# A change to a kernel

A Trainium2 kernel in raw Bass. Each change is traced through the code before it is run; then its result is given, and at the end why.

## The inputs

From the reference program:

~~~python
D_MODEL = 1024
BATCH = 1
SEQ = 128
DEPTH = 2
DEC_BATCH = 1
DEC_SEQ = 512
PAST_LEN = 128
GRID_W = 64
ROPE_BASE = 10000.0
EPS = 1e-6
Q_BLOCK = 128
DA_HEADS = 4
DA_DH = 64
DA_OUT = DA_HEADS * 2 * DA_DH
MLA_HEADS = 8
MLA_Q_RANK = 256
MLA_KV_RANK = 128
MLA_NOPE = 64
MLA_ROPE = 32
MLA_V = 64
MLA_OUT = MLA_HEADS * MLA_V
SWA_HEADS = 8
SWA_KV_HEADS = 2
SWA_DH = 64
WINDOW = 128
W_BLOCK = 128
SWA_OUT = SWA_HEADS * SWA_DH
IN_SIZES = (DA_OUT, DA_OUT, DA_OUT, MLA_Q_RANK, MLA_KV_RANK, MLA_ROPE,
            SWA_HEADS * SWA_DH, SWA_KV_HEADS * SWA_DH, SWA_KV_HEADS * SWA_DH)
IN_COLS = 3 * DA_OUT + MLA_Q_RANK + MLA_KV_RANK + MLA_ROPE + SWA_HEADS * SWA_DH + 2 * SWA_KV_HEADS * SWA_DH
N_EXPERTS = 16
EXPERT_FF = 1024
CAPACITY_FACTOR = 2
kernel_name = 'hybrid_flow_prefix_diffmla_swa_ec'
~~~

The reference program's inputs, by name, type and shape:

~~~text
x_prompt: float32 [1, 128, 1024]
x_sample: float32 [1, 512, 1024]
cache_da_k: float32 [1, 2, 128, 4, 128]
cache_da_v: float32 [1, 2, 128, 4, 128]
cache_mla_ckv: float32 [1, 2, 128, 128]
cache_mla_krope: float32 [1, 2, 128, 32]
cache_swa_k: float32 [1, 2, 128, 2, 64]
cache_swa_v: float32 [1, 2, 128, 2, 64]
c: float32 [1, 1024]
c_ctx: float32 [1024]
w_ada: float32 [2, 1024, 6144]
b_ada: float32 [2, 6144]
norm1: float32 [2, 1024]
norm2: float32 [2, 1024]
w_in: float32 [2, 1024, 2720]
da_lq1: float32 [2, 64]
da_lk1: float32 [2, 64]
da_lq2: float32 [2, 64]
da_lk2: float32 [2, 64]
da_subln: float32 [2, 128]
mla_q_norm: float32 [2, 256]
mla_w_qb: float32 [2, 256, 768]
mla_kv_norm: float32 [2, 128]
mla_w_kvb: float32 [2, 128, 1024]
swa_sink: float32 [2, 8]
w_gate: float32 [2, 1024, 3072]
w_br_da: float32 [2, 512, 1024]
w_br_mla: float32 [2, 512, 1024]
w_br_swa: float32 [2, 512, 1024]
w_o: float32 [2, 1024, 1024]
w_router: float32 [2, 1024, 16]
w_ff1: float32 [2, 16, 1024, 1024]
w_ff3: float32 [2, 16, 1024, 1024]
w_ff2: float32 [2, 16, 1024, 1024]
final_norm: float32 [1024]
~~~

## The kernel

This version passes the check below. Parts that the changes do not touch are left out, as marked.

~~~python
import math
from contextlib import ExitStack
import numpy as np
import concourse.bass as bass
from concourse import mybir
FP32 = mybir.dt.float32
FP32R = mybir.dt.float32r
ALU = mybir.AluOpType
ACT = mybir.ActivationFunctionType
AX = mybir.AxisListType
P = 128
D = 1024
KT = D // P
DEPTH = 2
NLAT, NPR, NCTX = 512, 128, 128
# ... lines 16 to 18 left out
LT = NLAT // P
# ... lines 20 to 34 left out
NE, FF = 16, 1024
CAP_L, CAP_P = 2 * NLAT // NE, 2 * NPR // NE
CAP = CAP_L + CAP_P
PAIRS = NE // 2
SLOTS_P = NE * CAP_P
NEG = -1.0e30
RING = 6
HALF = 4
# ... lines 43 to 117 left out
PAIR_CHUNKS = 2 * 12
# ... lines 119 to 122 left out
def _turns(parts):
    at, out = 0, {}
    for name, n in parts:
        out[name] = at
# ... lines 127 to 133 stand in the diff
    ("mla_heads", MLA_N + 3 * MH), ("mla_out", 16), ("sw_q", 4), ("sw_k", 1), ("sw_rot", 5), ("sw_v", TT),
    ("sw_s", SW_N), ("sw_out", 16), ("o", 8), ("norm2", 1), ("router", 1), ("gather_p", 2),
    ("pairs", 0)])
MM["combine_p"] = _mm_dense + PAIRS * PAIR_MM
# ... lines 138 to 140 left out
TR, _t_dense = _turns([
    ("cols", 1), ("ada", 1), ("da_ctx", 1), ("da_new", 1), ("da", DA_N + TT), ("mla_ctx", 1), ("mla_new", 1),
    ("mla", MLA_N + TT), ("sw_ctx", 1), ("sw_new", 1), ("sw", SW_N + TT), ("h_tok", TT), ("aff", 1),
    ("pos", 1), ("hot_p", 1), ("pairs", 0)])
T_LAYER = _t_dense + PAIRS * PAIR_T
OO, _o_dense = _turns([("da", DA_N), ("mla", MLA_N), ("sw", SW_N), ("pairs", 0)])
# ... lines 147 to 149 left out
AF0, AF1, BF0, BF1, AO, BO = range(6)
UNITS = 2
SPLITS = 4
UK = HALF // UNITS
# ... lines 154 to 160 stand in the diff
    h, t = divmod(i, TT)
    return MM["mla_heads"] + 3 + h * (TT + 3) + t + (3 if t >= 2 and h < MH - 1 else 0)
def mla_prep(h):
# ... lines 164 to 188 left out
def build(nc, a):
    ctx = ExitStack()
    with ctx:
        place = {}
        def sb(name, shape):
            cols_ = int(np.prod(shape[1:]))
            t = nc.alloc_sbuf_tensor_at(name, shape, FP32, offset=arena_at + place["end"])
            place[name] = arena_at + place["end"]
            place["end"] += (cols_ * 4 + 31) // 32 * 32
            assert place["end"] <= ARENA * 4, place["end"]
            return t
        def rounded(name, host, at, shape):
            return nc.alloc_sbuf_tensor_at(name, shape, FP32R, offset=place[host] + 4 * at)
        ARENA = 53184
        arena_at = (nc.sbuf_base + 31) // 32 * 32
        ctx.enter_context(nc.sbuf_tensor("arena", [P, ARENA], FP32))
        place["end"] = 0
        def sem(name):
            return ctx.enter_context(nc.semaphore(name))
        ring = [sb(f"ring{i}", [P, HALF, 512]) for i in range(RING)]
# ... lines 209 to 212 left out
        SCRATCH = 15872
        scratch = sb("scratch", [P, SCRATCH])
        pt = sb("pt", [P, 2, T])
        tmp = [sb(f"tmp{i}", [P, T]) for i in range(3)]
        rstd = tmp_r = sb("rstd", [P, T])
        const = sb("const", [P, CONST_COLS])
        rows = sb("rows", [NROWS, P])
# ... lines 220 to 226 stand in the diff
        ctx_in = sb("ctx_in", [P, 352])
        new_out = sb("new_out", [P, 512])
        stat = sb("stat", [P, 64])
        wr = sb("wr", [P, KT, NE])
        pos_t = sb("pos_t", [P, TT, NE])
        aff = sb("aff", [P, TT, NE])
        def c_(name, rows_=slice(0, P)):
# ... lines 234 to 238 left out
        def view(at, *shape):
            n = int(np.prod(shape))
            assert at + n <= SCRATCH, (at, shape)
            v = scratch[:, at:at + n]
            if len(shape) == 1:
                return v
            if len(shape) == 2:
                return v.rearrange("p (a b) -> p a b", b=shape[1])
            return v.rearrange("p (a b c) -> p a b c", b=shape[1], c=shape[2])
        ident = c_("ident")
        ones = c_("ones")
        da_q, da_k = view(0, 4, T), view(2560, 4, KEYS)
# ... lines 251 to 257 stand in the diff
        ml_k = [view(6400 + i * KEYS, KEYS) for i in range(2)]
        ml_otok = view(7936, TT, 512)
        ml_p = [view(10496 + i * T, T) for i in range(2)]
        ml_o = view(2048, 4, T)
        sw_q, sw_kraw = view(0, 4, T), view(2560, KEYS)
        sw_k = view(3328, 2, KEYS)
# ... lines 264 to 270 stand in the diff
        w_hi = [rounded(f"w_hi{i}", "h", i * UK * 512, [P, UK, 512]) for i in range(SPLITS)]
        x_hi = [rounded("xa_hi", "scratch", 6144, [P, KT, CAP]), rounded("xb_hi", "scratch", 7424, [P, KT, P])]
        x_lo = [rounded("xa_lo", "scratch", 6784, [P, KT, CAP]), rounded("xb_lo", "scratch", 8448, [P, KT, P])]
# ... lines 274 to 284 stand in the diff
        ROWS_OF = (CAP, P)
        LAT_OF = (slice(0, CAP_L), slice(P - CAP_L, P))
        PR_OF = (slice(CAP_L, CAP), slice(0, CAP_P))
        aff_e, work_e, mask_e = view(9472, T), view(10112, T), view(10752, T)
        cum_e = view(11392, T)
        ones_e, top8 = view(12032, T), view(12672, 8)
        mm = [ctx.enter_context(nc.psum_tensor(f"mm{i}", [P, 1024], FP32)) for i in range(2)]
        tp = ctx.enter_context(nc.psum_tensor("tp", [P, 1024], FP32))
        oo = [ctx.enter_context(nc.psum_tensor(f"oo{i}", [P, 512], FP32)) for i in range(2)]
        slot_in = [sem(f"slot{i}_in") for i in range(RING)]
        chunks_free = sem("chunks_free")
        mm_full = [sem(f"mm{i}_full") for i in range(2)]
        mm_empty = [sem(f"mm{i}_empty") for i in range(2)]
        t_full, t_empty = sem("t_full"), sem("t_empty")
        o_full = [sem(f"o{i}_full") for i in range(2)]
        o_empty = [sem(f"o{i}_empty") for i in range(2)]
        const_in, x_in = sem("const_in"), sem("x_in")
        small_in, ctx_kin, ctx_vin, sw_vin, wr_in = (sem("small_in"), sem("ctx_kin"), sem("ctx_vin"),
                                                     sem("sw_vin"), sem("wr_in"))
        small_free, layer_free = sem("small_free"), sem("layer_free")
        cols_ready, silu_e, silu_ready, mod_ready = (sem("cols_ready"), sem("silu_e"), sem("silu_ready"),
                                                     sem("mod_ready"))
        lam_e, lam_e_done = sem("lam_e"), sem("lam_e_done")
        sq_ready, sq_used, var_ready, r0_ready = sem("sq_ready"), sem("sq_used"), sem("var_ready"), sem("r0_ready")
        scaled, h_ready = sem("scaled"), sem("h_ready")
        da_roped, da_kctx_sent, nm_ready, p_mixed = (sem("da_roped"), sem("da_ctx_done"), sem("nm_ready"),
                                                     sem("p_mixed"))
        new_ready, new_sent, v_sent = sem("new_ready"), sem("new_sent"), sem("v_sent")
        ss_ready, o_ready = sem("ss_ready"), sem("o_ready")
        rs_ln, rs_done = sem("rs_ln"), sem("rs_done")
        e_ready, merged_ready = sem("e_ready"), sem("merged_ready")
        c_normed, kr_ready, mq_roped = sem("c_normed"), sem("kr_ready"), sem("mq_roped")
        sw_kready, sw_roped = sem("sw_kready"), sem("sw_roped")
        sink_in, sink_e = sem("sink_in"), sem("sink_e")
        x_ready = sem("x_ready")
        lg_ready, lg_e, aff_ready, pos_ready = sem("lg_ready"), sem("lg_e"), sem("aff_ready"), sem("pos_ready")
        hotp_ready, hot_ready, hotw_ready = sem("hotp_ready"), sem("hot_ready"), sem("hotw_ready")
        xhi_ready, xe_ready = sem("xhi_ready"), sem("xe_ready")
# ... lines 323 to 328 stand in the diff
            n = l * MM_USES[j % 2] + j // 2 + 1
            return n if e is None else n + e * (PAIR_MM // 2)
        def t_count(l, j, e):
# ... lines 332 to 336 left out
        def wait_mm_full(eng, l, j, e=None):
            eng.wait_ge(mm_full[j % 2], mm_count(l, j, e))
        def wait_mm_empty(eng, l, j, e=None):
            eng.wait_ge(mm_empty[j % 2], mm_count(l, j, e))
        def wait_mm_read(eng, l, j, e=None):
            eng.wait_ge(mm_empty[j % 2], mm_count(l, j, e) + 1)
        def wait_t_full(eng, l, j, e=None):
            eng.wait_ge(t_full, t_count(l, j, e))
        def wait_t_empty(eng, l, j, e=None):
            eng.wait_ge(t_empty, t_count(l, j, e))
        def wait_t_read(eng, l, j, e=None):
            eng.wait_ge(t_empty, t_count(l, j, e) + 1)
        def wait_o_full(eng, l, j, e=None):
            eng.wait_ge(o_full[j % 2], o_count(l, j, e))
        def wait_o_empty(eng, l, j, e=None):
            eng.wait_ge(o_empty[j % 2], o_count(l, j, e))
        def chunk_use(l, i, e=None):
# ... lines 354 to 359 stand in the diff
            sp.dma_start(const[:, :], a["const"]).then_inc(const_in, 16)
            sp.dma_start(tok[:, 0:LT, :], a["x_sample"][0].rearrange("(t p) c -> p t c", p=P)).then_inc(x_in, 16)
            sp.dma_start(tok[:, PRT, :], a["x_prompt"][0]).then_inc(x_in, 16)
# ... lines 363 to 378 left out
            with sp.Fori(0, DEPTH) as l:
# ... lines 380 to 414 left out
                with sp.Fori(0, PAIRS) as e:
# ... lines 416 to 418 left out
                    for half, blocks in ((0, hidden), (1, hidden), (0, out), (1, out)):
                        for w, c0 in blocks:
                            for k0 in (0, HALF):
                                sp.wait_ge(chunks_free, l * LAYER_CHUNKS + e * PAIR_CHUNKS + (i + 1))
                                sp.dma_start(ring[i % RING][:, :, :],
                                             a[w][l, 2 * e + half, k0 * P:(k0 + HALF) * P, c0:c0 + 512]
                                             .rearrange("(k p) c -> p k c", p=P)).then_inc(slot_in[i % RING], 16)
                                i += 1
            sp.wait_ge(y_ready, 2)
            sp.dma_start(a["y_sample"][0].rearrange("(t p) c -> p t c", p=P), tok[:, 0:LT, :]).then_inc(y_sent, 16)
            sp.dma_start(a["y_prompt"][0], tok[:, PRT, :]).then_inc(y_sent, 16)
            sp.wait_ge(y_sent, 32)
            sp.wait_ge(new_sent, DEPTH * NEW_STORES * 16)
            sp.wait_ge(v_sent, DEPTH * 2 * 16)
        @block.gpsimd
# ... lines 434 to 448 stand in the diff
                consumed(MM["da_out"] + 7, 3)
                consumed(MM["da_out"] + 15, 3)
                consumed(MM["mla_in"] + 3, 2)
                consumed(mla_prep(MH - 1) + 2, 2)
# ... lines 453 to 455 left out
                consumed(MM["sw_v"] + TT - 1, 2)
                consumed(MM["sw_out"] + 7, 3)
                consumed(MM["sw_out"] + 15, 3)
                consumed(MM["o"] + 3, 2)
# ... lines 460 to 466 stand in the diff
            pe.wait_ge(const_in, 16)
            pe.wait_ge(x_in, 32)
            for t in range(TT):
                pe.wait_ge(t_empty, t + 1)
                for k in range(KT):
                    last = pe.transpose(tp[:, k * P:(k + 1) * P], tok[:, t, k * P:(k + 1) * P], ident)
                last.then_inc(t_full, 1)
# ... lines 474 to 479 left out
            def norm_sum(l, turn, sq0, used0, tiles):
                wait_mm_empty(pe, l, turn)
# ... lines 482 to 487 left out
            def wait_chunks(l, i, n, e=None):
                for c in range(i, i + n):
                    pe.wait_ge(slot_in[c % RING], 16 * chunk_use(l, c, e))
            def weight(i, k, c0, c1):
                return ring[(i + k // HALF) % RING][:, k % HALF, c0:c1]
            def branch_out(l, chunk, turn, o_t):
                for m in range(KT):
# ... lines 495 to 497 left out
                    m0 = (m % 4) * P
# ... lines 499 to 535 left out
            def turn_outputs(l, j, o_tok, ready, n):
# ... lines 537 to 540 left out
                last.then_inc(t_full, 1)
# ... lines 542 to 551 left out
            with pe.Fori(0, DEPTH) as l:
                pe.wait_ge(small_in, l * SMALL_LOADS * 16 + SMALL_LOADS * 16)
                wait_t_empty(pe, l, TR["cols"])
                pe.transpose(tp[:, 0:NROWS], rows[:, :], ident[0:NROWS, 0:NROWS]).then_inc(t_full, 1)
# ... lines 556 to 567 stand in the diff
                pe.sem_inc(pe_waited, 1)
                for m in range(48):
                    last = pe.transpose(tp[:, 2 * m:2 * m + 2], ada_row[0:2, m * P:(m + 1) * P], ident[0:2, 0:2])
                last.then_inc(t_full, 1)
                norm_sum(l, MM["norm1"], 0, 0, KT)
                pe.wait_ge(ctx_kin, l * 64 + 64)
                wait_t_empty(pe, l, TR["da_ctx"])
                for m in range(4):
                    last = pe.transpose(tp[:, m * P:(m + 1) * P], da_ctx[:, m * P:(m + 1) * P], ident)
                last.then_inc(t_full, 1)
                pe.wait_ge(h_ready, l * 2 + 1)
                c = FIRST["in"]
                for name, cc in (("da_q", c), ("da_k", c + 2)):
                    wait_chunks(l, cc, 2)
                    for m in range(4):
                        j = MM[name] + m
                        wait_mm_empty(pe, l, j)
                        product(mm[j % 2], lambda k: weight(cc, k, m * P, (m + 1) * P), lambda k: h[:, k, :], KT)\
                            .then_inc(mm_full[j % 2], 1)
# ... lines 587 to 808 left out
                for g in range(2):
# ... lines 810 to 815 left out
                    last.then_inc(mm_full[j % 2], 1)
# ... lines 817 to 820 left out
                last.then_inc(t_full, 1)
                def gather(turn, g, e, of):
                    if g == 0:
                        pe.wait_ge(hot_ready, l * PAIRS + of + 1)
                    wait_mm_empty(pe, l, turn, e)
                    for k in range(4):
                        for t in range(LT):
                            last = pe.matmul(mm[turn % 2][:, k * P:(k + 1) * P],
                                             tok[:, t, (4 * g + k) * P:(4 * g + k + 1) * P],
# ... lines 830 to 843 stand in the diff
                    j = job_turn(q, last_pair)
                    out = mm[j % 2]
# ... lines 846 to 852 stand in the diff
                            for i, (a_, b_) in enumerate(((hi, w_lo), (lo, w_hi), (hi, w_hi))):
                                last = pe.matmul(out[0:rows_, bank:bank + 512], a_[:, k, 0:rows_],
                                                 b_[n % SPLITS][:, kk, :], start=(k == 0 and i == 0),
                                                 stop=(k == KT - 1 and i == 2))
                        last.then_inc(mm_full[j % 2] if c == JOB_UNITS - 1 else w_used, 1)
                def turn_hidden(q, turn, e):
                    half, n = q // 2, q % 2
                    rows_ = ROWS_OF[half]
                    pe.wait_ge(hid_ready, (l * PAIRS + e) * 4 + (q + 1))
                    wait_t_empty(pe, l, turn, e)
                    for k in range(4):
# ... lines 864 to 875 stand in the diff
                    job(BF1, e, last_pair)
                    wait_t_read(pe, l, t0 + 1, e)
                    job(AO, e, last_pair)
                    turn_hidden(BF0, t0 + 2, e)
                    if not last_pair:
                        gather(m0 + G0, 0, e, e + 1)
                    turn_hidden(BF1, t0 + 3, e)
                    if not last_pair:
# ... lines 884 to 907 stand in the diff
                for k in range(KT):
                    for g in range(2):
                        last = pe.matmul(mm[j % 2][:, k * P:(k + 1) * P], ye_ptok[:, g, k * P:(k + 1) * P],
                                         hotw_pt[:, g, :], start=(g == 0), stop=(g == 1))
                last.then_inc(mm_full[j % 2], 1)
            norm_sum(DEPTH, 0, 0, 0, KT)
            pe.wait_ge(h_ready, DEPTH * 2 + 1)
            for t in range(TT):
# ... lines 916 to 918 left out
                last.then_inc(t_full, 1)
        @block.scalar
        def _(act):
            def copy(out, in_, scale=1.0):
                return act.activation(out, in_, ACT.Copy, scale=scale)
# ... lines 924 to 939 left out
            def gates(l, turn):
                for m in range(KT):
# ... lines 942 to 945 left out
                    act.activation(tmp[m % 2][:, :], mm[j % 2][:, 0:T], ACT.Exp, scale=-1.0).then_inc(mm_empty[j % 2], 1)
            def exps(l, i0, i, j, out, width, sum_at):
                act.wait_ge(nm_ready, l * NM_LAYER + (i0 + i + 1))
                wait_mm_full(act, l, j)
                act.activation(out, mm[j % 2][:, 0:width], ACT.Exp, bias=stat[:, sum_at:sum_at + 1],
                               accum_out=stat[:, sum_at + 16:sum_at + 17])
            with act.Fori(0, DEPTH) as l:
                act.wait_ge(cols_ready, l + 1)
                lo, hi = ROWS["c"][0], ROWS["c_ctx"][1]
# ... lines 955 to 961 stand in the diff
                act.wait_ge(x_ready, l * 2 + 1)
                squares(l, KT, 0, 0, lambda k: x[:, k, :])
                first_rstd(l, 0)
                shifts(l, 0, 0)
                wait_t_full(act, l, TR["da_ctx"])
                copy(da_k[:, :, NLAT:T], tp[:, 0:512].rearrange("p (m t) -> p m t", m=4)).then_inc(t_empty, 1)
                for m in range(4):
                    j = MM["da_q"] + m
                    wait_mm_full(act, l, j)
                    copy(da_q[:, m, :], mm[j % 2][:, 0:T], DH ** -0.5).then_inc(mm_empty[j % 2], 1)
                for m in range(4):
# ... lines 973 to 975 left out
                    copy(da_k[:, m, T:KEYS], mm[j % 2][:, NLAT:T]).then_inc(mm_empty[j % 2], 1)
                for t in range(TT):
                    j = MM["da_v"] + t
                    wait_mm_full(act, l, j)
                    copy(da_v[:, t if t < LT else PRT + 1, :], mm[j % 2][:, 0:512]).then_inc(mm_empty[j % 2], 1)
# ... lines 981 to 993 left out
                def keep_squares(i):
                    o = OO["da"] + i
                    wait_o_full(act, l, o)
                    act.activation(rstd[:, 0:P], oo[o % 2][:, 0:P], ACT.Square,
                                   accum_out=stat[:, 32 + i % 8:33 + i % 8])
# ... lines 999 to 1136 left out
                for t in range(TT):
                    wait_t_full(act, l, TR["h_tok"] + t)
                    copy(tok[:, t, :], tp[:, :]).then_inc(t_empty, 1)
                for g in range(2):
                    j = MM["gather_p"] + g
                    wait_mm_full(act, l, j)
                    copy(xe_p[:, 4 * g:4 * g + 4, :],
                         mm[j % 2][:, :].rearrange("p (k s) -> p k s", k=4)).then_inc(mm_empty[j % 2], 1)
                wait_t_full(act, l, TR["hot_p"])
                copy(hotw_pt.rearrange("p g s -> p (g s)"), tp[:, 0:2 * P]).then_inc(t_empty, 1)
                def hi_of_chunk(n, e, last_pair=False):
                    i = N_DENSE + n
                    for u in range(UNITS):
                        m = UNITS * n + u
                        p = m - SPLITS
                        if p >= 0:
# ... lines 1153 to 1159 stand in the diff
                            .then_inc(w_hi_ready, 1)
                def hi_of_tokens(turn, g, e):
                    wait_mm_full(act, l, turn, e)
                    v = mm[turn % 2][:, 0:512].rearrange("p (k s) -> p k s", k=4)
                    copy(x_hi[0][:, 4 * g:4 * g + 4, LAT_OF[0]], v[:, :, 0:CAP_L])
                    copy(x_hi[1][:, 4 * g:4 * g + 4, LAT_OF[1]], v[:, :, CAP_L:]).then_inc(xhi_ready, 1)
# ... lines 1166 to 1170 left out
                def silu(q, e, last_pair):
                    j = job_turn(q, last_pair)
                    rows_ = ROWS_OF[q // 2]
# ... lines 1174 to 1176 left out
                def hi_of_hidden(q, turn, e):
                    rows_ = ROWS_OF[q // 2]
                    n = q % 2
                    wait_t_full(act, l, turn, e)
                    copy(hid_hi[:, 4 * n:4 * n + 4, 0:rows_],
                         tp[:, 0:512].rearrange("p (k s) -> p k s", k=4)[:, :, 0:rows_]).then_inc(hid_hi_ready, 1)
                def outputs(q, e, last_pair):
                    half = q - AO
                    j = job_turn(q, last_pair)
                    wait_mm_full(act, l, j, e)
# ... lines 1187 to 1208 stand in the diff
                        if n == 17:
                            silu(BF1, e, last_pair)
                        if n == 21:
                            outputs(AO, e, last_pair)
                            hi_of_hidden(BF0, t0 + 2, e)
                            if not last_pair:
                                hi_of_tokens(m0 + G0, 0, e)
                            hi_of_hidden(BF1, t0 + 3, e)
# ... lines 1217 to 1234 stand in the diff
                act.wait_ge(ye_stored, 32 * PAIRS * l + (32 * PAIRS + 32))
                act.dma_start(ye_ptok, a["ye_pr"].rearrange("e s c -> (e s) c").rearrange("(g p) c -> p g c", p=P))\
                    .then_inc(ye_back, 16)
# ... lines 1238 to 1240 left out
            for t in range(TT):
                wait_t_full(act, DEPTH, t)
                copy(tok[:, t, :], tp[:, :]).then_inc(t_empty, 1)
            act.drain()
            act.sem_inc(y_ready, 2)
        @block.vector
        def _(dve):
            def tt(out, in0, in1, op):
                return dve.tensor_tensor(out, in0, in1, op)
            def ts(out, in0, s1, op0, s2=None, op1=None):
                if op1 is None:
                    return dve.tensor_scalar(out, in0, s1, None, op0)
                return dve.tensor_scalar(out, in0, s1, s2, op0, op1)
            def stt(out, in0, s, in1, op0, op1):
                return dve.scalar_tensor_tensor(out=out, in0=in0, scalar=s, in1=in1, op0=op0, op1=op1)
# ... lines 1256 to 1304 left out
            def turn_probs(l, j, i, n):
                wait_t_full(dve, l, j)
                dve.tensor_copy(pt[:, i % 2, 0:n * P], tp[:, 0:n * P]).then_inc(t_empty, 1)
            for t in range(TT):
                dve.wait_ge(t_full, t + 1)
                dve.tensor_copy(x[:, :, t * P:(t + 1) * P],
                                tp[:, :].rearrange("p (k t) -> p k t", k=KT)).then_inc(t_empty, 1)
            dve.memset(ctx_in[:, :], 0.0)
            dve.drain()
            dve.sem_inc(x_ready, 1)
            dve.sem_inc(layer_free, 1)
            with dve.Fori(0, DEPTH) as l:
                wait_t_full(dve, l, TR["cols"])
                dve.tensor_copy(cols[:, :], tp[:, 0:NROWS])
                dve.drain()
                dve.sem_inc(t_empty, 1)
                dve.sem_inc(cols_ready, 1)
                dve.wait_ge(silu_e, l + 1)
                ts(silu_t[:, :], silu_t[:, :], 1.0, ALU.add)
                dve.drain()
                dve.reciprocal(silu_t[:, :], silu_t[:, :])
# ... lines 1326 to 1333 stand in the diff
                dve.tensor_reduce(lam[:, 0:2], bc[:, 0:4 * DH].rearrange("p (g d) -> p g d", g=2)[:, :, 0:DH],
                                  AX.X, ALU.add).then_inc(lam_e, 1)
                dve.wait_ge(lam_e_done, l + 1)
                tt(lam[:, 4:5], lam[:, 3:4], lam[:, 2:3], ALU.subtract)
# ... lines 1338 to 1343 stand in the diff
                   cols[:, b0:b0 + 48].unsqueeze(2).to_broadcast([P, 48, 2]), ALU.add).then_inc(t_empty, 1)
                dve.drain()
                for n, name in enumerate(("norm1", "norm2")):
# ... lines 1347 to 1554 left out
                def f(v):
                    return v.bitcast(FP32)
                def select(of):
                    for half in range(2):
                        last = tt(hot[:, :, half, :], c_("iota").unsqueeze(1).to_broadcast([P, LT, CAP_L]),
                                  pos_t[:, 0:LT, bass.ds(2 * of + half, 1)].to_broadcast([P, LT, CAP_L]),
                                  ALU.is_equal)
                    last.then_inc(hot_ready, 1)
                def weigh(of):
                    for half in range(2):
# ... lines 1565 to 1577 stand in the diff
                    for half in range(2):
                        cs = LAT_OF[half]
                        last = tt(x_lo[half][:, 4 * g:4 * g + 4, cs], v[:, :, half * CAP_L:(half + 1) * CAP_L],
                                  f(x_hi[half][:, 4 * g:4 * g + 4, cs]), ALU.subtract)
                    last.then_inc(mm_empty[turn % 2], 1)
                def lo_of_prompt(of):
                    dve.wait_ge(xhi_ready, (l * PAIRS + of) * 3 + 3)
# ... lines 1585 to 1589 left out
                    dve.sem_inc(xe_ready, 1)
                def hidden(q, e, last_pair):
                    j = job_turn(q, last_pair)
                    rows_ = ROWS_OF[q // 2]
                    n = q % 2
                    dve.wait_ge(silu_out, (l * PAIRS + e) * 4 + (q + 1))
                    tt(hid[0:rows_, n * 512:(n + 1) * 512], mm[j % 2][0:rows_, 512:1024], tmp[n][0:rows_, 0:512],
                       ALU.mult).then_inc(mm_empty[j % 2], 1)
                    dve.drain()
                    dve.sem_inc(hid_ready, 1)
                def lo_of_hidden(q, e):
                    rows_ = ROWS_OF[q // 2]
                    n = q % 2
                    dve.wait_ge(hid_hi_ready, (l * PAIRS + e) * 4 + (q + 1))
# ... lines 1604 to 1628 stand in the diff
                            lo_of_hidden(BF1, e)
# ... lines 1630 to 1641 stand in the diff
                lo_of_chunk(0, 0)
                lo_of_chunk(1, 0)
# ... lines 1644 to 1652 stand in the diff
                    stt(x[:, k, NLAT:T], mm[j % 2][:, k * P:(k + 1) * P], mod[:, 40 + k, 1:2], x[:, k, NLAT:T],
                        ALU.mult, ALU.add)
                dve.drain()
                for s in (mm_empty[j % 2], x_ready, small_free, layer_free):
                    dve.sem_inc(s, 1)
# ... lines 1658 to 1687 left out
~~~

## The check

Each version is built for the chip and then run in the instruction-level simulator with its race detector on. The run must end, and the outputs must be finite and agree with the reference within bounds. A version can fail by a data race, a semaphore race, a deadlock, NaN or inf, wrong values, a read of memory that it has not written, or a refusal by the build. The simulator fills memory that was never written with NaN and refuses most reads of bytes that still belong to an earlier tile. The race detector takes semaphore waits and drains, with what follows from them, as order. Queue order serves between TensorE's matmuls and transposes, except in the row-tile case below; on another engine it does not order a compute instruction's write after an earlier compute instruction's read, whatever the distance. It also counts as data races, when nothing orders them, two engines on one PSUM bank and 32-partition quadrant, reads included; two matmuls from different row tiles of one tiling mode into one bank and quadrant; and two Pool instructions in which different Q7 cores both read or both write the same 16 partitions, the cores being counted from each operand's start partition. A wait on an engine's compute instruction covers its earlier compute instructions. Most reads of SBUF or PSUM bytes last written under another tensor's name are refused, padding included.

## Change 1, to the kernel above

~~~diff
--- before.py
+++ after.py
@@ -127,7 +127,7 @@
         at += n
     return out, at
 DA_N, SW_N, MLA_N = TT * DA_H, TT * SW_H, TT * MH
-PAIR_MM, PAIR_T, PAIR_O = 8, 5, 8
+PAIR_MM, PAIR_T, PAIR_O = 8, 4, 8
 MM, _mm_dense = _turns([
     ("ada", 12), ("norm1", 1), ("da_q", 4), ("da_k", 4), ("da_rot", 8), ("da_v", TT), ("da_s", 2 * DA_N),
     ("da_out", 16), ("mla_in", 4), ("mla_norm", 2), ("kr_rot", 1), ("mla_v", KEY_TILES),
@@ -154,7 +154,12 @@
 PAIR_UNITS = PAIR_CHUNKS * UNITS
 JOB_UNITS = 4 * UNITS
 USED_PAIR = PAIR_UNITS - 6
+ADA_JOB = 2 * UNITS
+ADA_UNITS = 12 * ADA_JOB
+LAYER_UNITS = ADA_UNITS + PAIRS * PAIR_UNITS
+LAYER_USED = ADA_UNITS - 12 + PAIRS * USED_PAIR
 G0, G1 = 5, 6
+COMBINE_AT = JOB_UNITS // 2
 def job_turn(q, last):
     return MM["pairs"] + 2 + (q if q < BO else (5 if last else 7))
 def mla_s(i):
@@ -220,7 +225,9 @@
         cols = sb("cols", [P, NROWS])
         mod = sb("mod", [P, 48, 2])
         gain = sb("gain", [P, 2, KT, 2])
-        silu_c = sb("silu_c", [P, KT, 2])
+        sb("silu_c", [P, 2, KT, 2])
+        c_hi = nc.alloc_sbuf_tensor_at("c_hi", [P, KT, 2], FP32R, offset=place["silu_c"])
+        c_lo = nc.alloc_sbuf_tensor_at("c_lo", [P, KT, 2], FP32R, offset=place["silu_c"] + 8 * KT)
         silu_t = sb("silu_t", [P, 2 * KT])
         bc = sb("bc", [P, 4 * DH + SW_H + 2])
         lam = sb("lam", [P, 8])
@@ -251,7 +258,7 @@
         da_v = view(5632, KEY_TILES, 512)
         da_o = view(8704, 2, 512)
         da_p = [[view(9728 + (2 * i + m) * T, T) for m in range(2)] for i in range(2)]
-        da_ctx = view(9728, 512)
+        da_ctx = view(0, 512)
         cq, ckv = view(0, 2, T), view(1280, KEYS)
         ml_v = view(2048, KEY_TILES, 512)
         ml_q = [view(5120 + i * T, T) for i in range(2)]
@@ -264,7 +271,7 @@
         sw_v = view(4864, KEY_TILES, SW_KV * DH)
         sw_o = view(5632, 2, 512)
         sw_p = [view(6656 + i * 512, 512) for i in range(2)]
-        ada_row = view(0, 6 * D)
+        ada_row = view(9728, 6 * D)
         xe_p = view(0, KT, SLOTS_P)
         ye_ptok = view(0, 2, D)
         w_lo = [rounded(f"w_lo{i}", "scratch", 2048 + i * UK * 512, [P, UK, 512]) for i in range(SPLITS)]
@@ -274,11 +281,13 @@
         hid = view(9472, FF)
         hid_hi = rounded("hid_hi", "h", 2 * CHUNK, [P, KT, P])
         hid_lo = rounded("hid_lo", "scratch", 10496, [P, KT, P])
-        ye = view(11520, D)
+        ye_hi = rounded("ye_hi", "scratch", 11520, [P, D])
+        ye_lo = rounded("ye_lo", "tmp0", 0, [P, D])
         ye_pr = view(12544, D)
         hot = view(13568, LT, 2, CAP_L)
         hotw = view(14080, LT, 2, CAP_L)
-        hotw_t = view(14592, NLAT)
+        hot_t = rounded("hot_t", "scratch", 14592, [P, NLAT])
+        aff_slot = stat[:, 63:64]
         hot_p = view(15104, NE, CAP_P)
         hotw_p = view(15360, NE, CAP_P)
         hotw_pt = view(15616, 2, P)
@@ -323,6 +332,7 @@
         w_hi_ready, w_ready, w_used = sem("w_hi_ready"), sem("w_ready"), sem("w_used")
         silu_out, hid_ready, hid_hi_ready = sem("silu_out"), sem("hid_ready"), sem("hid_hi_ready")
         ye_stored, ye_back, ye_done = sem("ye_stored"), sem("ye_back"), sem("ye_done")
+        ye_hi_ready, aff_slot_ready = sem("ye_hi_ready"), sem("aff_slot_ready")
         y_ready, y_sent = sem("y_ready"), sem("y_sent")
         pe_waited = sem("pe_waited")
         def mm_count(l, j, e):
@@ -354,6 +364,14 @@
             before = LAYER_CHUNKS // RING + (1 if i % RING < LAYER_CHUNKS % RING else 0)
             n = l * before + i // RING + 1
             return n if e is None else n + e * (PAIR_CHUNKS // RING)
+        def pair_part(l, e, m):
+            return l * LAYER_UNITS + e * PAIR_UNITS + (ADA_UNITS + m + 1)
+        def pair_used(l, e, p):
+            return l * LAYER_USED + e * USED_PAIR + (ADA_UNITS - 12 + p - p // JOB_UNITS + 1)
+        def ada_part(l, m):
+            return l * LAYER_UNITS + (m + 1)
+        def ada_used(l, p):
+            return l * LAYER_USED + (p - p // ADA_JOB + 1)
         block = ctx.enter_context(nc.Block())
         @block.sync
         def _(sp):
@@ -434,15 +452,16 @@
         def _(pool):
             pool.sem_inc(chunks_free, RING)
             pool.sem_inc(small_free, 1)
-            for s in (*mm_empty, t_empty, *o_empty, w_used):
+            for s in (*mm_empty, t_empty, *o_empty):
                 pool.sem_inc(s, 1)
             pool.sem_inc(ye_stored, 32)
             with pool.Fori(0, DEPTH) as l:
                 def consumed(turn, n, e=None):
                     wait_mm_full(pool, l, turn, e)
                     pool.sem_inc(chunks_free, n)
-                for b in range(12):
-                    consumed(MM["ada"] + b, 2)
+                for n in range(24):
+                    pool.wait_ge(w_ready, ada_part(l, n * UNITS + UNITS - 1))
+                    pool.sem_inc(chunks_free, 1)
                 consumed(MM["da_q"] + 3, 2)
                 consumed(MM["da_k"] + 3, 2)
                 consumed(MM["da_v"] + TT - 1, 2)
@@ -460,7 +479,7 @@
                 consumed(MM["o"] + 7, 2)
                 with pool.Fori(0, PAIRS) as e:
                     for n in range(PAIR_CHUNKS):
-                        pool.wait_ge(w_ready, (l * PAIRS + e) * PAIR_UNITS + (n + 1) * UNITS)
+                        pool.wait_ge(w_ready, pair_part(l, e, n * UNITS + UNITS - 1))
                         pool.sem_inc(chunks_free, 1)
         @block.tensor
         def _(pe):
@@ -556,12 +575,16 @@
                 pe.wait_ge(silu_ready, l + 1)
                 for b in range(12):
                     j = MM["ada"] + b
-                    wait_chunks(l, 2 * b, 2)
                     wait_mm_empty(pe, l, j)
-                    for k in range(KT):
-                        last = pe.matmul(mm[j % 2][0:2, 0:512], silu_c[:, k, :], weight(2 * b, k, 0, 512),
-                                         start=(k == 0), stop=(k == KT - 1))
-                    last.then_inc(mm_full[j % 2], 1)
+                    for c in range(ADA_JOB):
+                        m = ADA_JOB * b + c
+                        pe.wait_ge(w_ready, ada_part(l, m))
+                        for kk in range(UK):
+                            k = c * UK + kk
+                            for i, (a_, b_) in enumerate(((c_hi, w_lo), (c_lo, w_hi), (c_hi, w_hi))):
+                                last = pe.matmul(mm[j % 2][0:2, 0:512], a_[:, k, :], b_[m % SPLITS][:, kk, :],
+                                                 start=(k == 0 and i == 0), stop=(k == KT - 1 and i == 2))
+                        last.then_inc(mm_full[j % 2] if c == ADA_JOB - 1 else w_used, 1)
                 wait_mm_read(pe, l, MM["ada"] + 10)
                 wait_mm_read(pe, l, MM["ada"] + 11)
                 wait_t_empty(pe, l, TR["ada"])
@@ -830,14 +853,16 @@
                                              hot[:, t, :, :].rearrange("p a s -> p (a s)"),
                                              start=(t == 0), stop=(t == LT - 1))
                     last.then_inc(mm_full[turn % 2], 1)
-                def turn_hot(turn, e, of):
-                    pe.wait_ge(hotw_ready, l * PAIRS + of + 1)
-                    wait_t_empty(pe, l, turn, e)
-                    for t in range(LT):
-                        last = pe.transpose(tp[:, t * P:(t + 1) * P], hotw[:, t, :, :].rearrange("p a s -> p (a s)"),
-                                            ident)
-                    last.then_inc(t_full, 1)
-                def job(q, e, last_pair):
+                def combine(k, of):
+                    if k == 0:
+                        pe.wait_ge(ye_done, l * PAIRS + of + 1)
+                    j = OO["pairs"] + k
+                    wait_o_empty(pe, l, j, of)
+                    for i, y in enumerate((ye_lo, ye_hi)):
+                        last = pe.matmul(oo[j % 2][:, :], y[:, k * P:(k + 1) * P], hot_t[:, :],
+                                         start=(i == 0), stop=(i == 1))
+                    last.then_inc(o_full[j % 2], 1)
+                def job(q, e, last_pair, before=None):
                     half = q % 2 if q >= AO else q // 2
                     rows_ = ROWS_OF[half]
                     hi, lo = (hid_hi, hid_lo) if q >= AO else (x_hi[half], x_lo[half])
@@ -846,7 +871,9 @@
                     wait_mm_empty(pe, l, j, e)
                     for c in range(JOB_UNITS):
                         n = JOB_UNITS * q + c
-                        pe.wait_ge(w_ready, (l * PAIRS + e) * PAIR_UNITS + (n + 1))
+                        if before is not None and COMBINE_AT <= n < COMBINE_AT + KT:
+                            combine(n - COMBINE_AT, before)
+                        pe.wait_ge(w_ready, pair_part(l, e, n))
                         bank = (c // (2 * UNITS)) * 512
                         for kk in range(UK):
                             k = (c % (2 * UNITS)) * UK + kk
@@ -864,12 +891,17 @@
                         last = pe.transpose(tp[:, k * P:k * P + rows_],
                                             hid[0:rows_, (4 * n + k) * P:(4 * n + k + 1) * P],
                                             ident[0:rows_, 0:rows_])
+                    if q == AF0:
+                        pe.wait_ge(hotw_ready, l * PAIRS + e + 1)
+                        for t in range(LT):
+                            last = pe.transpose(tp[:, (LT + t) * P:(LT + t + 1) * P],
+                                                hotw[:, t, :, :].rearrange("p a s -> p (a s)"), ident)
                     last.then_inc(t_full, 1)
-                def pair(e, last_pair=False):
-                    m0, t0 = MM["pairs"] + 2, TR["pairs"] + 1
+                def pair(e, before=None, last_pair=False):
+                    m0, t0 = MM["pairs"] + 2, TR["pairs"]
                     pe.wait_ge(xe_ready, l * PAIRS + e + 1)
-                    job(AF0, e, last_pair)
-                    job(AF1, e, last_pair)
+                    job(AF0, e, last_pair, before)
+                    job(AF1, e, last_pair, before)
                     turn_hidden(AF0, t0, e)
                     job(BF0, e, last_pair)
                     turn_hidden(AF1, t0 + 1, e)
@@ -884,24 +916,14 @@
                         gather(m0 + G1, 1, e, e + 1)
                     wait_t_read(pe, l, t0 + 3, e)
                     job(BO, e, last_pair)
-                    pe.wait_ge(ye_done, l * PAIRS + e + 1)
-                    if last_pair:
-                        wait_t_read(pe, l, TR["pairs"] + 5, e - 1)
-                    for k in range(KT):
-                        j = OO["pairs"] + k
-                        wait_o_empty(pe, l, j, e)
-                        pe.matmul(oo[j % 2][:, :], ye[:, k * P:(k + 1) * P], hotw_t, start=True, stop=True)\
-                            .then_inc(o_full[j % 2], 1)
-                    if not last_pair:
-                        turn_hot(t0 + 4, e, e + 1)
                 gather(MM["pairs"], 0, None, 0)
                 gather(MM["pairs"] + 1, 1, None, 0)
-                turn_hot(TR["pairs"], None, 0)
-                wait_t_read(pe, l, TR["pairs"])
-                pe.sem_inc(pe_waited, 1)
-                with pe.Fori(0, PAIRS - 1) as e:
-                    pair(e)
-                pair(PAIRS - 1, True)
+                pair(0)
+                with pe.Fori(1, PAIRS - 1) as e:
+                    pair(e, e - 1)
+                pair(PAIRS - 1, PAIRS - 2, True)
+                for k in range(KT):
+                    combine(k, PAIRS - 1)
                 pe.wait_ge(ye_back, l * 16 + 16)
                 j = MM["combine_p"]
                 wait_mm_empty(pe, l, j)
@@ -955,7 +977,23 @@
                 act.activation(silu_t[:, :], cols[:, lo:hi], ACT.Exp, scale=-1.0).then_inc(silu_e, 1)
                 act.wait_ge(lam_e, l + 1)
                 act.activation(lam[:, 2:4], lam[:, 0:2], ACT.Exp).then_inc(lam_e_done, 1)
+                def hi_of_ada(b):
+                    for m in range(ADA_JOB * b, ADA_JOB * (b + 1)):
+                        p = m - SPLITS
+                        if p >= 0:
+                            if p % ADA_JOB == ADA_JOB - 1:
+                                wait_mm_full(act, l, MM["ada"] + p // ADA_JOB)
+                            else:
+                                act.wait_ge(w_used, ada_used(l, p))
+                        i, u = divmod(m, UNITS)
+                        if u == 0:
+                            act.wait_ge(slot_in[i % RING], 16 * chunk_use(l, i))
+                        copy(w_hi[m % SPLITS][:, :, :], ring[i % RING][:, u * UK:(u + 1) * UK, :])\
+                            .then_inc(w_hi_ready, 1)
+                hi_of_ada(0)
                 for b in range(12):
+                    if b < 11:
+                        hi_of_ada(b + 1)
                     j = MM["ada"] + b
                     wait_mm_full(act, l, j)
                     copy(ada_row[0:2, b * 512:(b + 1) * 512], mm[j % 2][0:2, 0:512]).then_inc(mm_empty[j % 2], 1)
@@ -1153,7 +1191,7 @@
                             if p % JOB_UNITS == JOB_UNITS - 1:
                                 wait_mm_full(act, l, job_turn(p // JOB_UNITS, last_pair), e)
                             else:
-                                act.wait_ge(w_used, (l * PAIRS + e) * USED_PAIR + (p - p // JOB_UNITS + 2))
+                                act.wait_ge(w_used, pair_used(l, e, p))
                         if u == 0:
                             act.wait_ge(slot_in[i % RING], 16 * chunk_use(l, i, e))
                         copy(w_hi[m % SPLITS][:, :, :], ring[i % RING][:, u * UK:(u + 1) * UK, :])\
@@ -1187,22 +1225,21 @@
                     if half == 0:
                         act.wait_ge(ye_stored, 32 * (l * PAIRS + e) + 32)
                     copy(ye_pr[PR_OF[half], :], mm[j % 2][PR_OF[half], :])
-                    copy(ye[LAT_OF[half], :], mm[j % 2][LAT_OF[half], :]).then_inc(mm_empty[j % 2], 1)
+                    copy(ye_hi[LAT_OF[half], :], mm[j % 2][LAT_OF[half], :], aff_slot[LAT_OF[half], :])\
+                        .then_inc(ye_hi_ready, 1)
                     act.drain()
-                    if half == 1:
-                        act.sem_inc(ye_done, 1)
                     act.dma_start(a["ye_pr"][2 * e + half], ye_pr[PR_OF[half], :]).then_inc(ye_stored, 16)
                 def pair(e, last_pair=False):
-                    m0, t0 = MM["pairs"] + 2, TR["pairs"] + 1
+                    m0, t0 = MM["pairs"] + 2, TR["pairs"]
                     for n in range(2, PAIR_CHUNKS if last_pair else PAIR_CHUNKS + 2):
-                        if n == PAIR_CHUNKS + 1:
-                            outputs(BO, e, last_pair)
                         hi_of_chunk(n, e, last_pair)
                         if n == 5:
                             silu(AF0, e, last_pair)
                         if n == 9:
                             silu(AF1, e, last_pair)
                             hi_of_hidden(AF0, t0, e)
+                            act.activation(hotw[:, :, :, :].rearrange("p t a s -> p (t a s)"), tp[:, NLAT:2 * NLAT],
+                                           ACT.Copy, accum_out=aff_slot).then_inc(aff_slot_ready, 1)
                         if n == 13:
                             silu(BF0, e, last_pair)
                             hi_of_hidden(AF1, t0 + 1, e)
@@ -1217,18 +1254,12 @@
                             if not last_pair:
                                 hi_of_tokens(m0 + G1, 1, e)
                                 hi_of_prompt(e + 1)
-                    if last_pair:
-                        outputs(BO, e, last_pair)
-                    else:
-                        wait_t_full(act, l, t0 + 4, e)
-                        copy(hotw_t, tp[:, 0:NLAT]).then_inc(t_empty, 1)
+                    outputs(BO, e, last_pair)
                 hi_of_chunk(0, 0)
                 hi_of_chunk(1, 0)
                 hi_of_tokens(MM["pairs"], 0, None)
                 hi_of_tokens(MM["pairs"] + 1, 1, None)
                 hi_of_prompt(0)
-                wait_t_full(act, l, TR["pairs"])
-                copy(hotw_t, tp[:, 0:NLAT]).then_inc(t_empty, 1)
                 with act.Fori(0, PAIRS - 1) as e:
                     pair(e)
                 pair(PAIRS - 1, True)
@@ -1326,8 +1357,12 @@
                 dve.drain()
                 for g, name in enumerate(("c", "c_ctx")):
                     lo, hi = ROWS[name]
-                    last = tt(silu_c[:, :, g], silu_t[:, g * KT:(g + 1) * KT], cols[:, lo:hi], ALU.mult)
-                last.then_inc(silu_ready, 1)
+                    tt(silu_t[:, g * KT:(g + 1) * KT], silu_t[:, g * KT:(g + 1) * KT], cols[:, lo:hi], ALU.mult)
+                dve.drain()
+                silu_v = silu_t[:, :].rearrange("p (g k) -> p k g", g=2)
+                dve.tensor_copy(c_hi[:, :, :], silu_v)
+                dve.drain()
+                tt(c_lo[:, :, :], silu_v, c_hi[:, :, :].bitcast(FP32), ALU.subtract).then_inc(silu_ready, 1)
                 tt(bc[:, 0:DH], bc[:, 0:DH], bc[:, DH:2 * DH], ALU.mult)
                 tt(bc[:, 2 * DH:3 * DH], bc[:, 2 * DH:3 * DH], bc[:, 3 * DH:4 * DH], ALU.mult)
                 dve.drain()
@@ -1338,6 +1373,11 @@
                 dve.drain()
                 tt(lam[:, 5:6], lam[:, 4:5], bc[:, 4 * DH + SW_H:4 * DH + SW_H + 1], ALU.subtract)
                 tt(lam[:, 7:8], col("subln"), bc[:, 4 * DH + SW_H + 1:4 * DH + SW_H + 2], ALU.mult)
+                for m in range(ADA_UNITS):
+                    i, u = divmod(m, UNITS)
+                    dve.wait_ge(w_hi_ready, ada_part(l, m))
+                    tt(w_lo[m % SPLITS][:, :, :], ring[i % RING][:, u * UK:(u + 1) * UK, :],
+                       w_hi[m % SPLITS][:, :, :].bitcast(FP32), ALU.subtract).then_inc(w_ready, 1)
                 b0 = ROWS["b_ada"][0]
                 wait_t_full(dve, l, TR["ada"])
                 tt(mod[:, :, :], tp[:, 0:96].rearrange("p (m g) -> p m g", g=2),
@@ -1565,13 +1605,30 @@
                         last = tt(hotw[:, :, half, :], hot[:, :, half, :],
                                   aff[:, 0:LT, bass.ds(2 * of + half, 1)].to_broadcast([P, LT, CAP_L]), ALU.mult)
                     last.then_inc(hotw_ready, 1)
-                def lo_of_chunk(n, e):
+                def spread(k, of):
+                    j = OO["pairs"] + k
+                    wait_o_full(dve, l, j, of)
+                    stt(x[:, k, 0:NLAT], oo[j % 2][:, :], mod[:, 40 + k, 0:1], x[:, k, 0:NLAT], ALU.mult, ALU.add)\
+                        .then_inc(o_empty[j % 2], 1)
+                def outputs(q, e, last_pair):
+                    half = q - AO
+                    j = job_turn(q, last_pair)
+                    rows_ = LAT_OF[half]
+                    dve.wait_ge(ye_hi_ready, (l * PAIRS + e) * 2 + (half + 1))
+                    stt(ye_lo[rows_, :], mm[j % 2][rows_, :], aff_slot[rows_, :], f(ye_hi[rows_, :]),
+                        ALU.mult, ALU.subtract).then_inc(mm_empty[j % 2], 1)
+                    if half == 1:
+                        dve.drain()
+                        dve.sem_inc(ye_done, 1)
+                def lo_of_chunk(n, e, before=None):
                     i = N_DENSE + n
                     for u in range(UNITS):
                         m = UNITS * n + u
-                        dve.wait_ge(w_hi_ready, (l * PAIRS + e) * PAIR_UNITS + (m + 1))
+                        dve.wait_ge(w_hi_ready, pair_part(l, e, m))
                         tt(w_lo[m % SPLITS][:, :, :], ring[i % RING][:, u * UK:(u + 1) * UK, :],
                            f(w_hi[m % SPLITS][:, :, :]), ALU.subtract).then_inc(w_ready, 1)
+                        if before is not None and 0 <= m - SPLITS - COMBINE_AT < KT:
+                            spread(m - SPLITS - COMBINE_AT, before)
                 def lo_of_tokens(turn, g, e, of):
                     dve.wait_ge(xhi_ready, (l * PAIRS + of) * 3 + (g + 1))
                     v = mm[turn % 2][:, 0:512].rearrange("p (k s) -> p k s", k=4)
@@ -1604,25 +1661,28 @@
                     tt(hid_lo[:, 4 * n:4 * n + 4, 0:rows_],
                        tp[:, 0:512].rearrange("p (k s) -> p k s", k=4)[:, :, 0:rows_],
                        f(hid_hi[:, 4 * n:4 * n + 4, 0:rows_]), ALU.subtract).then_inc(t_empty, 1)
-                def pair(e, last_pair=False):
-                    m0, t0 = MM["pairs"] + 2, TR["pairs"] + 1
+                def pair(e, before=None, last_pair=False):
+                    m0, t0 = MM["pairs"] + 2, TR["pairs"]
                     for n in range(2, PAIR_CHUNKS if last_pair else PAIR_CHUNKS + 2):
-                        lo_of_chunk(n, e)
-                        if n == 3 and not last_pair:
-                            select(e + 1)
-                            dve.drain()
-                            weigh(e + 1)
+                        lo_of_chunk(n, e, before)
                         if n == 5:
                             hidden(AF0, e, last_pair)
                         if n == 9:
                             hidden(AF1, e, last_pair)
+                            dve.wait_ge(aff_slot_ready, l * PAIRS + e + 1)
+                            ts(hot_t[:, :], tp[:, NLAT:2 * NLAT], 0.0, ALU.is_gt)
                             lo_of_hidden(AF0, e)
+                            if not last_pair:
+                                select(e + 1)
+                                dve.drain()
+                                weigh(e + 1)
                         if n == 13:
                             hidden(BF0, e, last_pair)
                             lo_of_hidden(AF1, e)
                         if n == 17:
                             hidden(BF1, e, last_pair)
                         if n == 21:
+                            outputs(AO, e, last_pair)
                             lo_of_hidden(BF0, e)
                             if not last_pair:
                                 lo_of_tokens(m0 + G0, 0, e, e + 1)
@@ -1630,12 +1690,7 @@
                             if not last_pair:
                                 lo_of_tokens(m0 + G1, 1, e, e + 1)
                                 lo_of_prompt(e + 1)
-                    for k in range(KT):
-                        j = OO["pairs"] + k
-                        wait_o_full(dve, l, j, e)
-                        stt(x[:, k, 0:NLAT], oo[j % 2][:, :], mod[:, 40 + k, 0:1], x[:, k, 0:NLAT], ALU.mult, ALU.add)\
-                            .then_inc(o_empty[j % 2], 1)
-                    dve.drain()
+                    outputs(BO, e, last_pair)
                 select(0)
                 dve.drain()
                 weigh(0)
@@ -1644,9 +1699,13 @@
                 lo_of_tokens(MM["pairs"], 0, None, 0)
                 lo_of_tokens(MM["pairs"] + 1, 1, None, 0)
                 lo_of_prompt(0)
-                with dve.Fori(0, PAIRS - 1) as e:
-                    pair(e)
-                pair(PAIRS - 1, True)
+                pair(0)
+                with dve.Fori(1, PAIRS - 1) as e:
+                    pair(e, e - 1)
+                pair(PAIRS - 1, PAIRS - 2, True)
+                for k in range(KT):
+                    spread(k, PAIRS - 1)
+                dve.drain()
                 j = MM["combine_p"]
                 wait_mm_full(dve, l, j)
                 for k in range(KT):
~~~

### Trace

1. Hunks in order.
 - `PAIR_T` 5→4: turns of `tp` per pair.
 - `ADA_JOB`=4, `ADA_UNITS`=48, `LAYER_UNITS`=48+8·48, `LAYER_USED`=36+8·42, `COMBINE_AT`=4.
 - `silu_c` becomes FP32R `c_hi`, `c_lo`.
 - `da_ctx` 9728→0; `ada_row` 0→9728.
 - `ye` becomes `ye_hi` (scratch 11520) and `ye_lo` (on `tmp0`); `hotw_t` becomes FP32R `hot_t`; `aff_slot` is `stat` column 63.
 - New semaphores `ye_hi_ready`, `aff_slot_ready`; new count helpers.
 - Pool: `w_used` start removed; ada chunks freed on `w_ready`.
 - PE: ada by split units; `turn_hot` folded into `turn_hidden(AF0)`; `combine` moved into the next pair.
 - ACT: `hi_of_ada`, scaled `ye_hi`, `hotw` accumulation.
 - DVE: `c_hi`/`c_lo`, ada `w_lo`, `spread`, `outputs`, `hot_t`; `select`/`weigh` moved to n==9.

2. Counts. Ada job b increments `w_used` 3 times, 36 in all. `ada_used(0,0)`=1, p=2→3, p=4→4-1+1=4: the first unit of job 1 is the fourth increment. `pair_used(0,0,0)`=36+0-0+1=37, and p=8 gives 36+8-1+1=44, after job 0's seven increments. The old `+2` carried the initial increment, which Pool no longer gives. `w_ready`: ada unit 47 gives 48; pair 0 unit 0 gives 49. For n=25 in pair e, m=51 gives e·48+48+52, which is unit 3 of pair e+1. All agree.

3. Ada on ACT and PE: can it lock? `hi_of_ada(0)` fills m=0..3 without a wait. At b=0, `hi_of_ada(1)` waits for units 0..2 by `w_used` and unit 3 by `mm_full` of job 0, then the copy frees `mm`. Job 2 needs job 0's bank, freed at b=0, and its units come from `hi_of_ada(2)` at b=1. b=10 makes job 11; b=11 only copies. DVE enters its 48 units after `lam_e_done`, which ACT gives before `hi_of_ada(0)`. It moves.

4. Ada buffers. Unit m: i=m//2, u=m%2, k=2c+kk; for c=3 this is chunk 2b+1, rows 2,3, so k=6,7: right. `w_lo[m%4]` is rewritten after `w_hi_ready` for m, which follows PE's use of m-4; PE had waited for `w_ready` of m-4, so DVE's read of that `w_hi` is over too. Pool frees a chunk on its second `w_ready`, after both ACT and DVE read the ring. The first four writes of the next layer have no `w_used` wait: ACT's last `outputs(BO...)` waited for the final job's `mm_full`, and DVE is past it too. The first four in pair 0 follow ACT's waits on every ada job.

5. `c_hi`/`c_lo`: 16 floats each, at 0 and 64 bytes of a 128-byte place. The order is `dve.drain()`, `tensor_copy(c_hi...)`, `dve.drain()`, subtraction with `silu_ready`. PE waits for `silu_ready`. Written under their own names first; closed.

6. Moved views. `ada_row` covers 9728..15872, exactly SCRATCH. Its ACT writes follow `cols_ready`, which DVE gives after `combine_p` of the previous layer; `ye_pr` stores were waited on before `ye_ptok`. PE then transposes it, `wait_mm_read` preceding. `w_lo` 2048..6144 is disjoint. `da_ctx` at 0..512 shares bytes with `da_q`: ACT writes `da_q` only after `wait_t_full(act, l, TR["da_ctx"])`, so PE has finished reading. The DMA's gate is left out; `layer_free` and `small_free` are both raised after `combine_p`, when `ye_ptok` is dead.

7. `tp` at AF0. Hidden turns use columns 0..511, `hotw` columns 512..1023, the other bank. One `t_full` follows both. ACT reads both banks; DVE waits for `aff_slot_ready` before `ts(hot_t...)`, and `lo_of_hidden` frees the turn. So the two engines never read one bank together. The ACT output into `hotw` follows the transposes through `t_full`, and `weigh(e+1)` follows DVE's `aff_slot_ready` wait. The row sum has one nonzero term among 512, the slot's affinity: correct.

8. `aff_slot` on ACT: is the later read as a scale ordered after its own write? ACT → `aff_slot_ready` → DVE → `t_empty` → PE's turn of AF1 → `t_full` → ACT at n==13, before `outputs(AO)` at n==21. That chain orders it. The next pair's write waits on a turn that needs `hidden(AF0)` of pair e+1, which follows `outputs(BO)` on DVE with its drain.

9. `ye_lo` has 1024 columns on `tmp0` (640) and the first 384 of `tmp1`. Does `silu` of the next pair overwrite it before `combine` reads it? `hidden` reads `tmp[n][0:rows_, 0:512]`. `combine` k=0..3 sits at units 4..7 of job AF0, reading columns 0..511; `silu(AF0)` follows that job's `mm_full`. k=4..7 sits at units 8..11, reading tmp0 512..639 and tmp1 0..383; `silu(AF1)` follows job AF1. The overlap fits exactly. In the other direction, `outputs(AO)` writes after `hidden(BF1)`, which ends in a drain. Both halves, rows 0:64 and 64:128, write all columns under `ye_lo` and `ye_hi`, so nothing is read under a foreign name.

10. `outputs`. ACT reads `mm`, raises `ye_hi_ready`; DVE waits, reads the same `mm`, frees it. The reads cannot collide. stt operands all start at partition 0 or 64, with only one tensor in PSUM. `ye_done` comes after DVE's drain, covering `hot_t` as well, so the removed `wait_t_read` of the old turn has a successor. ACT's per-partition scale is the pointer form the Trainium skill's ScalarE page allows.

11. `hot_t` is rewritten at n==9 after `hidden(AF1)`, hence after job AF1 and every combine of e-1. `select(e+1)` likewise follows the gather of e, through `xhi_ready`.

12. `combine` against `spread`. Spread k runs at m=8+k, after `w_hi` m, which needed unit 4+k finished; combine k precedes that unit on PE. Combine k needs spread k-2 at m=6+k, which needs only unit 2+k. `hidden(AF0)` stands after m=11, when spreads 0..3 are done; combines 4 and 5 need 2 and 3. AF1 needs BO's bank, released after m=51 of the previous pair, whose last waits are on job BO itself. For the last pair, DVE follows `outputs(BO)` with eight spreads against PE's eight combines. No cycle. Successive updates of one x[:, k] are separated by `hidden`'s drains, so the removed drain leaves no gap.

13. Values: `ye_hi + ye_lo` equals output times affinity, and `hot_t` is 0 or 1 from positive affinities, the same combination as before. The riskiest access is `ye_lo` on `tmp0`/`tmp1`, closed by `if before is not None and COMBINE_AT <= n < COMBINE_AT + KT:` against `silu`'s `mm_full`. No fault is found; the unprinted `da_ctx` gate and `stat` columns leave a small doubt. The forecast is a pass.

Verdict before the run: it passes the check (chance of passing: 83 in 100).

### Result

The version passed the check.

## Why change 1 passed

A near version failed with a data race:

~~~text
RaceCondition: Single-core race (core 0)
WRITE(tmp0_60) without proper synchronization with prior op READ(ye_lo_96) which is PE instruction #3156, but this WRITE is only synchronized with PE instructions through #3155.
Prior Instruction I-6600 :  PE Matmult wait:S[o1_empty]>=R[PE_tmp_6585] out=[dt.float32@oo1_set:[[512, 128], [1, 512]]] in=[dt.float32r@hot_t_97_set:[[512, 128], [1, 512]], dt.float32r@ye_lo_96_set+384:[[1024, 128], [1, 128]]] start_tensor_calc=True stop_tensor_calc=False tile_size=(128, 128) tile_position=(0, 0) 
[cut]
~~~

From that version to this one:

~~~diff
--- before.py
+++ after.py
@@ -872,4 +872,6 @@
                     for c in range(JOB_UNITS):
                         n = JOB_UNITS * q + c
+                        if before is not None and COMBINE_AT <= n < COMBINE_AT + KT:
+                            combine(n - COMBINE_AT, before)
                         pe.wait_ge(w_ready, pair_part(l, e, n))
                         bank = (c // (2 * UNITS)) * 512
@@ -881,6 +883,4 @@
                                                  stop=(k == KT - 1 and i == 2))
                         last.then_inc(mm_full[j % 2] if c == JOB_UNITS - 1 else w_used, 1)
-                        if before is not None and COMBINE_AT <= n < COMBINE_AT + KT:
-                            combine(n - COMBINE_AT, before)
                 def turn_hidden(q, turn, e):
                     half, n = q // 2, q % 2
~~~

The easiest place to break is `ye_lo`, laid on `tmp0` and `tmp1`. The next pair's `silu(AF0)` must not write `tmp0` while the earlier pair's `ye_lo` is still being read by `combine`.

`JOB_UNITS` is 8, so job AF0 holds units 0 to 7 and `combine` k=0..3 falls at units 4 to 7. In the passing code the call stands before `pe.wait_ge(w_ready, pair_part(l, e, n))`. Combine 3 is therefore issued before unit 7, whose last matmul raises `mm_full`. By the stated check rule a wait on a compute instruction covers that engine's earlier compute instructions, so whoever waits for that `mm_full` is also after the `ye_lo` read.

The near version called `combine` after `last.then_inc(mm_full[j % 2] if c == JOB_UNITS - 1 else w_used, 1)`. Combine 3 then came after that increment. The message fits: the read is `ye_lo_96_set+384` with 128 columns into `oo1`, which is k=3 on `oo[1]`, first of its two matmuls. The `tmp0` write is ordered only through PE #3155, the read is #3156. The writer is likely `silu(AF0)`, whose body is left out; the message does not name it.

Combines 4 to 7 sit at units 8 to 11, well before AF1's `mm_full` at unit 15, in either version.

On a chip. No chip run of this version is shown, and a pass in the simulator leaves that open.

The trace in hindsight. The forecast was right. Step 9 decided it: it found the overlap of `ye_lo` with `tmp0` and `tmp1` and set combine k=0..3 against job AF0's `mm_full`. Step 12, "combine k precedes that unit on PE", supplies the placement that the near version lacked, and step 13 names the same line. No step that the forecast rests on is false. Step 3's "without a wait" is inexact: `hi_of_ada(0)` has no wait on PE, but it does wait on `slot_in` for each chunk. Step 9's "`silu(AF0)` follows that job's `mm_full`" rests on the left-out body of `silu`, and step 13's "positive affinities" on left-out lines. For the simulator the pass settles the two admitted doubts, the `da_ctx` load gate and the `stat` columns.

To carry over. When work that reads a buffer shared with another tensor is slipped into a loop, check on which side of the loop's last increment it is issued, because a waiter on that increment is ordered only after what was issued up to it.
